# A change to a kernel

A Trainium2 kernel in Tile for eight cores. Each change is traced through the code before it is run; then its result is given, and at the end why.

## The inputs

From the reference program:

~~~python
D_MODEL = 2048
BATCH = 1
SEQ = 1024
DEPTH = 1
D_MIX = D_MODEL
SB_HEADS = 8
SB_HEAD_DIM = 128
SB_WIDTH = SB_HEADS * SB_HEAD_DIM
DF_HEADS = 8
DF_QK_DIM = 64
DF_V_DIM = 2 * DF_QK_DIM
DF_WIDTH = DF_HEADS * DF_V_DIM
ROPE_DIM = DF_QK_DIM // 4
ROPE_THETA = 500000.0
PLE_DIM = 256
Q_BLOCK = 128
NORM_EPS = 1e-6
SUBLN_EPS = 1e-5
LAMBDA_STD = 0.1
IN_SIZES = (SB_WIDTH, SB_WIDTH, SB_WIDTH, SB_WIDTH,
            DF_HEADS * 2 * DF_QK_DIM, DF_HEADS * 2 * DF_QK_DIM,
            DF_WIDTH, DF_WIDTH)
IN_COLS = sum(IN_SIZES)
kernel_name = "hybrid_stickbreak_diffattn_ple"
_drawn_inputs = setup_float32
def setup_float32(seed: int = 0) -> dict:
    key = jax.random.key(0)
    ks = jax.random.split(key, 16)
    f32 = jnp.float32
    nrm = lambda k, shape, scale: jax.random.normal(k, shape, f32) * scale
    return {
        "x": nrm(ks[0], (BATCH, SEQ, D_MODEL), 1.0),
        "p": nrm(ks[1], (DEPTH, BATCH, SEQ, PLE_DIM), 1.0),
        "norm_mix_g": 1.0 + nrm(ks[2], (DEPTH, D_MODEL), 0.02),
        "w_in": nrm(ks[3], (DEPTH, D_MODEL, IN_COLS), D_MODEL ** -0.5),
        "lambda_q1": nrm(ks[4], (DEPTH, DF_QK_DIM), LAMBDA_STD),
        "lambda_k1": nrm(ks[5], (DEPTH, DF_QK_DIM), LAMBDA_STD),
        "lambda_q2": nrm(ks[6], (DEPTH, DF_QK_DIM), LAMBDA_STD),
        "lambda_k2": nrm(ks[7], (DEPTH, DF_QK_DIM), LAMBDA_STD),
        "subln_g": 1.0 + nrm(ks[8], (DEPTH, DF_V_DIM), 0.02),
        "w_out": nrm(ks[9], (DEPTH, D_MIX, D_MODEL), D_MIX ** -0.5),
        "norm_ple_g": 1.0 + nrm(ks[10], (DEPTH, D_MODEL), 0.02),
        "w_ple_gate": nrm(ks[11], (DEPTH, D_MODEL, D_MODEL), D_MODEL ** -0.5),
        "w_ple_proj": nrm(ks[12], (DEPTH, PLE_DIM, D_MODEL), PLE_DIM ** -0.5),
        "norm_final_g": 1.0 + nrm(ks[13], (D_MODEL,), 0.02),
    }
def setup_float32(seed=0):
    import zlib
    import numpy as np
    out = dict(_drawn_inputs(seed))
    spreads = {}
    factors = {'norm_mix_g': 3.93,
     'lambda_k1': 6.312,
     'lambda_q2': 6.707,
     'subln_g': 69.371,
     'norm_ple_g': 200.0,
     'norm_final_g': 21.283,
     'p': 3.172,
     'w_ple_gate': 4.517,
     'w_ple_proj': 3.175}
    for name, (base, spread) in spreads.items():
        noise = np.random.default_rng([zlib.crc32(name.encode()), seed]).standard_normal(out[name].shape)
        drawn = base * np.exp(spread * noise) if base else spread * noise
        out[name] = __import__('jax').numpy.asarray(drawn.astype(out[name].dtype))
    for name, factor in factors.items():
        out[name] = (out[name] * factor).astype(out[name].dtype)
    return out
def setup_inputs():
    return {k: jnp.asarray(v).astype(jnp.bfloat16) for k, v in setup_float32(0).items()}
~~~

## The kernel

This version passes the check below. Parts that the changes do not touch are left out, as marked.

~~~python
import ml_dtypes
import numpy as np
import concourse.bass as bass
from concourse.libnrt import PhysicalAddress, get_dma_mask_from_physical, logical_to_physical_core_id
from concourse import mybir
F32 = mybir.dt.float32
BF16 = mybir.dt.bfloat16
F16 = mybir.dt.float16
AF = mybir.ActivationFunctionType
OP = mybir.AluOpType
AX = mybir.AxisListType
CORES = ("core_a", "core_b", "hbm")
S = 1024
D = 2048
NT = 8
KB = 16
# ... lines 17 to 22 left out
def _chip(arm):
# ... lines 24 to 27 left out
    free = {r: get_dma_mask_from_physical(arm.pa.phys, ph) for r, ph in enumerate(phys)}
# ... lines 29 to 33 left out
    for r in range(8):
        to.append((PhysicalAddress.from_phys(phys[r], node_id=node), masks[r]))
# ... lines 36 to 40 left out
def _rope_tables():
    inv = (500000.0 ** (-np.arange(0, 16, 2, dtype=np.float32) / 16.0)).astype(np.float32)
    ang = (np.arange(S, dtype=np.float32)[:, None] * inv[None, :]).astype(np.float32)
    c, s = np.cos(ang).T, np.sin(ang).T
    cos = np.ones((128, S), np.float32)
    sin = np.zeros((128, S), np.float32)
# ... lines 47 to 56 left out
def kernel(tc, ins, outs):
    nc = tc.nc
    x, p, w_in = ins["x"], ins["p"], ins["w_in"]
# ... lines 60 to 62 left out
    cos_d = nc.inline_tensor(cos_np, name="rope_cos")
    sin_d = nc.inline_tensor(sin_np, name="rope_sin")
# ... lines 65 to 67 left out
    tri_d = nc.inline_tensor(tri_np.astype(ml_dtypes.bfloat16), name="tri_tab")
    from contextlib import ExitStack
    with ExitStack() as st:
        big = st.enter_context(tc.tile_pool(name="big", bufs=1))
        con = st.enter_context(tc.tile_pool(name="con", bufs=1))
        tmp = st.enter_context(tc.tile_pool(name="tmp", bufs=2))
        sml = st.enter_context(tc.tile_pool(name="sml", bufs=4))
        psm = st.enter_context(tc.tile_pool(name="psm", bufs=2, space=bass.MemoryType.PSUM))
        K = 1024
        xT = [big.tile([128, S], BF16, name=f"xT{k}", tag=f"xT{k}", offset=k * 2 * K) for k in range(KB)]
        o = 32 * K
        wseg = {}
        for nm in ("sbk", "sbq", "dfk", "dfq", "sbg", "dfg"):
            wseg[nm] = big.tile([128, KB, 128], BF16, name="w" + nm, tag="w" + nm, offset=o)
            o += 4 * K
        wv = big.tile([128, KB, 256], BF16, name="wv", tag="wv", offset=o)
        o = 64 * K
        wo = [None] * KB
        for k in range(8):
            wo[k] = big.tile([128, D], BF16, name=f"wo{k}", tag=f"wo{k}", offset=o)
            o += 4 * K
        od = o
        xr = [big.tile([128, 2, S], BF16, name=f"xr{j}", tag=f"xr{j}", offset=od + (j % 4) * 4 * K) for j in range(8)]
        acc_a = big.tile([128, S], F32, name="acc_a", tag="acc_a", offset=od + 16 * K)
        acc_b = big.tile([128, S], F32, name="acc_b", tag="acc_b", offset=od + 20 * K)
        accb = big.tile([128, S], BF16, name="accb", tag="accb", offset=od + 24 * K)
        aoff = {}
        cur = 128 * K
        def at(nm, shape, dt, nbytes):
            nonlocal cur
            t = big.tile(shape, dt, name=nm, tag=nm, offset=cur)
            aoff[nm] = cur
            cur += nbytes
            return t
        def small(ap, shape, nm, dt=BF16, eng=None):
            t = con.tile(shape, dt, name=nm, tag=nm)
            (eng or nc.sync).dma_start(out=t[:], in_=ap)
            return t
        SEG = dict(sbq=0, sbk=1, sbv=2, sbg=3, dfq=4, dfk=5, dfv=6, dfg=7)
        w_r = w_in[0].rearrange("(kb p) n -> p kb n", p=128)
        def wsl(nm):
            return w_r[:, :, bass.ds(pid * 128 + SEG[nm] * 1024, 128)]
        gm_b = small(ins["norm_mix_g"][0].rearrange("(kb p) -> p kb", p=128), [128, KB], "gm_b", eng=nc.scalar)
        eye_f = small(eye_d[:, :], [128, 128], "eye_f", F32, nc.scalar)
        wst = []
        for j in range(8):
            if j % 2 == 0:
                for nm in ("sbk", "sbq"):
                    nc.sync.dma_start(out=wseg[nm][:, 2 * j:2 * j + 4, :], in_=wsl(nm)[:, 2 * j:2 * j + 4, :])
            nc.sync.dma_start_transpose(out=xr[j][:], in_=x[0, :, j * 256:(j + 1) * 256])
        nc.sync.dma_start(out=wv[:, :, 0:128], in_=wsl("sbv"))
        nc.sync.dma_start(out=wv[:, :, 128:256], in_=wsl("dfv"))
        for nm in ("dfk", "dfq"):
            nc.sync.dma_start(out=wseg[nm][:], in_=wsl(nm))
        cosT = big.tile([128, S], F32, name="cosT", tag="cosT", offset=od)
        sinT = big.tile([128, S], F32, name="sinT", tag="sinT", offset=od + 4 * K)
        wple = big.tile([128, 2, D], BF16, name="wple", tag="wple", offset=od + 24 * K)
        eye_b = con.tile([128, 128], BF16, name="eye_b")
        nc.vector.tensor_copy(eye_b[:], eye_f[:])
        gm = con.tile([128, KB], F32, name="gm")
        nc.vector.tensor_copy(gm[:], gm_b[:])
        ones = con.tile([128, 128], BF16, name="ones")
        nc.vector.memset(ones[:], 1.0)
        rstd = con.tile([128, NT], F32, name="rstd")
        qT = at("qT", [128, S], BF16, 2 * K)
        kT = at("kT", [128, S], BF16, 2 * K)
        sil_s = at("sil_s", [128, S], BF16, 2 * K)
        mix_s = at("mix_s", [128, S], BF16, 2 * K)
        rstd_bc = at("rstd_bc", [128, S], F32, 4 * K)
        qz = [at(f"qz{c}", [128, S], F16, 2 * K) for c in range(2)]
        kd = at("kd", [128, S], F16, 2 * K)
        sil_d = at("sil_d", [128, S], BF16, 2 * K)
        mix_d = at("mix_d", [128, S], BF16, 2 * K)
        v_sb = [at(f"v{t}", [128, 256], BF16, 512) for t in range(NT)]
        mhalf = con.tile([128, 1], F32, name="mhalf")
        nc.vector.memset(mhalf[:], -0.5)
        def rsqrt_pool(dst, ssum, n, eps):
            v = sml.tile([128, 1], F32, name="v", tag="v")
            nc.gpsimd.tensor_scalar(out=v[:], in0=ssum, scalar1=1.0 / n, scalar2=eps, op0=OP.mult, op1=OP.add)
            nc.gpsimd.tensor_tensor(out=dst, in0=v[:], in1=mhalf[:], op=OP.pow)
# ... lines 148 to 195 stand in the diff
            sg = tmp.tile([128, 512], F32, name="sg", tag="gs", bufs=3)
            nc.scalar.activation(sg[:], gs[:], AF.Tanh, scale=0.5)
            nc.gpsimd.tensor_scalar(out=gs[:], in0=gs[:], scalar1=0.5, scalar2=None, op0=OP.mult)
            nc.gpsimd.tensor_tensor(out=sg[:], in0=gs[:], in1=sg[:], op=OP.mult)
            nc.vector.tensor_tensor(out=dst[:, sl], in0=gs[:], in1=sg[:], op=OP.add)
        def proj_v(t):
            ps = psm.tile([128, 256], F32, name="pv", tag="p")
# ... lines 203 to 229 stand in the diff
                c1 = min(W, c0 + 512)
                nc.tensor.matmul(z[:, c0:c1], qT[:, i * 128:(i + 1) * 128], kT[:, c0:c1], start=True, stop=True)
            nb = tmp.tile([128, S], F32, name="nb", tag="f4")
            nc.scalar.activation(nb[:, 0:W], z[:, 0:W], AF.Tanh, scale=-0.5 * SB_SCALE)
            nc.vector.tensor_scalar(out=nb[:, 0:W], in0=nb[:, 0:W], scalar1=0.5, scalar2=0.5, op0=OP.mult, op1=OP.add)
            nc.gpsimd.affine_select(out=nb[:, i * 128:W], in_=nb[:, i * 128:W], pattern=[[-1, 128]],
                                    compare_op=OP.is_gt, fill=1.0, base=0, channel_multiplier=1)
            P = tmp.tile([128, S + 8], F32, name="P", tag="P")
# ... lines 238 to 258 stand in the diff
            nm = sml.tile([128, 2], F32, name="nm", tag="nm")
            for c in range(2):
                s = psm.tile([128, S], F32, name="s", tag="s")
                for c0 in range(0, W, 512):
                    c1 = min(W, c0 + 512)
                    last = c1 == W
# ... lines 265 to 283 stand in the diff
            ss = sml.tile([128, 1], F32, name="ss2", tag="ss")
            jk = tmp.tile([128, 128], F32, name="jk", tag="rb")
# ... lines 286 to 305 stand in the diff
        nc.sync.dma_start(out=sinT[:], in_=sin_d[:, :])
        lam_t = con.tile([128, 4, 64], BF16, name="lam_t")
        for n, nm in enumerate(("lambda_q1", "lambda_k1", "lambda_q2", "lambda_k2")):
            nc.sync.dma_start(out=lam_t[:, n, :], in_=ins[nm][:, :].to_broadcast([128, 64]))
        sub_b = small(ins["subln_g"][0].rearrange("(p o) -> p o", o=1), [128, 1], "sub_b")
        gsub = con.tile([128, 1], F32, name="gsub")
        nc.vector.tensor_scalar(out=gsub[:], in0=sub_b[:], scalar1=1.0 - LAMBDA_INIT, scalar2=None, op0=OP.mult)
        for nm in ("sbg", "dfg"):
            nc.sync.dma_start(out=wseg[nm][:], in_=wsl(nm))
        for k in range(8):
            nc.sync.dma_start(out=wo[k][:], in_=ins["w_out"][0, k * 128:(k + 1) * 128, :])
        nc.sync.dma_start(out=wple[:], in_=ins["w_ple_proj"][0].rearrange("(kb p) n -> p kb n", p=128))
        xl = con.tile([128, D], BF16, name="xl")
# ... lines 319 to 326 stand in the diff
                    me, to = _chip(arm)
                    cc.remote_dma_fused([
                        bass.RemoteDMATransfer(
                            dma_engine_mask=mask, srcs=[src[:, r * 128:(r + 1) * 128]],
# ... lines 331 to 336 stand in the diff
        for c in range(2):
            nc.vector.scalar_tensor_tensor(out=jl[:], in0=lam_t[:, 2 * c, :], scalar=1.0, in1=lam_t[:, 2 * c + 1, :],
                                           op0=OP.mult, op1=OP.mult, accum_out=d12[:, c:c + 1])
# ... lines 340 to 396 stand in the diff
        for cb in range(4):
            cs = slice(cb * 512, (cb + 1) * 512)
            for k in range(8):
                nc.tensor.matmul(acc[cb], rec_d[:, k, :], wo[8 + k][:, cs], start=False, stop=(k == 7))
            nc.vector.tensor_tensor(out=hh[:, cs], in0=acc[cb], in1=xl[:, cs], op=OP.add)
            hg = tmp.tile([128, 512], BF16, name="hg", tag="q0")
            nc.vector.tensor_tensor(out=hg[:], in0=hh[:, cs], in1=gple[:, cs], op=OP.mult)
            jk = tmp.tile([128, 512], F32, name="jk2", tag="gs", bufs=3)
            nc.scalar.activation(jk[:], hh[:, cs], AF.Square, accum_out=ss4[:, cb:cb + 1])
            tp = psm.tile([128, 4, 128], BF16, name="htp", tag="t", bufs=1)
            for j in range(4):
                nc.tensor.transpose(tp[:, j, :], hg[:, j * 128:(j + 1) * 128], eye_b[:])
            nc.scalar.activation(hT[:, cb * 4:(cb + 1) * 4, :], tp[:], AF.Copy)
        sst = con.tile([128, 1], F32, name="sst")
        nc.vector.reduce_sum(out=sst[:], in_=ss4[:], axis=AX.X)
        rple = con.tile([128, 1], F32, name="rple")
        rsqrt_pool(rple[:], sst[:], D, 1e-6)
        nc.gpsimd.tensor_scalar(out=rple[:], in0=rple[:], scalar1=0.5, scalar2=None, op0=OP.mult)
        gfin = big.tile([128, D], BF16, name="gfin", tag="gfin", offset=od)
        nc.sync.dma_start(out=gfin[:], in_=ins["norm_final_g"][:].rearrange("(o d) -> o d", o=1).to_broadcast([128, D]))
        g01 = psm.tile([128, 2, 512], F32, name="g01", tag="s")
        g23 = psm.tile([128, 2, 512], F32, name="g23", tag="s")
        gac = [g01[:, 0, :], g01[:, 1, :], g23[:, 0, :], g23[:, 1, :]]
        h2g = big.tile([128, D], F32, name="h2g", tag="h2g", offset=aoff["rstd_bc"])
        st4 = con.tile([128, 4], F32, name="st4")
        for cb in range(4):
            for k in range(8):
                nc.tensor.matmul(gac[cb], hT[:, k, :], wg[k][:, cb * 512:(cb + 1) * 512], start=(k == 0), stop=False)
        for cb in range(4):
            cs = slice(cb * 512, (cb + 1) * 512)
            for k in range(8, KB):
                nc.tensor.matmul(gac[cb], hT[:, k, :], wg[k][:, cs], start=False, stop=(k == KB - 1))
            sg = tmp.tile([128, 512], F32, name="sg2", tag="gs", bufs=3)
            nc.scalar.activation(sg[:], gac[cb], AF.Tanh, scale=rple[:])
            nc.vector.scalar_tensor_tensor(out=sg[:], in0=sg[:], scalar=1.0, in1=ple[:, cs], op0=OP.add, op1=OP.mult)
            nc.vector.tensor_tensor(out=hh[:, cs], in0=hh[:, cs], in1=sg[:], op=OP.add)
            jk = tmp.tile([128, 512], F32, name="jk3", tag="gs", bufs=3)
            nc.scalar.activation(jk[:], hh[:, cs], AF.Square, accum_out=st4[:, cb:cb + 1])
            nc.gpsimd.tensor_tensor(out=h2g[:, cs], in0=hh[:, cs], in1=gfin[:, cs], op=OP.mult)
        stt = con.tile([128, 1], F32, name="stt")
        nc.vector.reduce_sum(out=stt[:], in_=st4[:], axis=AX.X)
        rfin = con.tile([128, 1], F32, name="rfin")
        rsqrt_pool(rfin[:], stt[:], D, 1e-6)
# ... lines 440 to 445 stand in the diff
                me = arm.logical % 8
                if me:
                    pa, mask = _to_first(arm)
                    cc.remote_dma(every[:, me, :], res[:], remote_sem=cc.sems[0], pid=pa.pnc, routing_id=pa.rid,
                                  dma_engine_mask=mask)
                else:
                    cc.wait_entry_barrier(synchronizes=[every[:]])
                    n = 0
                    for r in range(1, 8):
                        ph = logical_to_physical_core_id(arm.logical + r, arm.node_id_4, trn_type="TRN2")
                        n += bin(get_dma_mask_from_physical(ph, arm.pa.phys)).count("1")
                    nc.sync.dma_start(out=out[0, 0:128, :], in_=res[:])
                    cc.wait_inc(cc.sems[0], n, acquire=[every[:]])
                    for r in range(1, 8):
                        nc.sync.dma_start(out=out[0, r * 128:(r + 1) * 128, :], in_=every[:, r, :])
~~~

## The check

Each version is built for the chip and then run in the instruction-level simulator with its race detector on. The run must end, and the outputs must be finite and agree with the reference within bounds. A version can fail by a data race, a semaphore race, a deadlock, NaN or inf, wrong values, a read of memory that it has not written, or a refusal by the build. The simulator fills memory that was never written with NaN and refuses most reads of bytes that still belong to an earlier tile. Tile gives a tile its slot at its first write; tiles of one tag take their slots in the order in which the code first writes them, while other ready work may be reordered; a deadlock over slots is found when the kernel is built.

## Change 1, to the kernel above

~~~diff
--- before.py
+++ after.py
@@ -148,48 +148,58 @@
         def startup():
             kps = psm.tile([128, S], F32, name="kps", tag="s")
             qps = psm.tile([128, S], F32, name="qps", tag="s")
+            sqs = []
             for kb in range(KB):
                 raw = xr[kb // 2][:, kb % 2, :]
                 nc.vector.tensor_scalar(out=xT[kb][:], in0=raw, scalar1=gm[:, kb:kb + 1], scalar2=None, op0=OP.mult)
-                own = kb in (1, 3, 5, 7, 9)
                 if kb < 2:
-                    nc.scalar.activation((acc_b if own else acc_a)[:], raw, AF.Square)
+                    nc.scalar.activation((acc_b if kb else acc_a)[:], raw, AF.Square)
                 else:
-                    sq = tmp.tile([128, S], BF16, name="sq", tag="w2", bufs=3)
+                    sq = tmp.tile([128, S], BF16, name="sq", tag="w2", bufs=4)
                     nc.scalar.activation(sq[:], raw, AF.Square)
-                    if own:
+                    if kb in (3, 5, 7, 9):
                         nc.gpsimd.tensor_tensor(out=acc_b[:], in0=acc_b[:], in1=sq[:], op=OP.add)
+                    elif kb < 12:
+                        nc.vector.tensor_tensor(out=acc_a[:], in0=acc_a[:], in1=sq[:], op=OP.add)
                     else:
-                        dst = accb if kb == KB - 1 else acc_a
-                        nc.vector.tensor_tensor(out=dst[:], in0=acc_a[:], in1=sq[:], op=OP.add)
-                if kb == 12:
-                    nc.vector.tensor_tensor(out=acc_a[:], in0=acc_a[:], in1=acc_b[:], op=OP.add)
+                        sqs.append(sq)
+                if kb == 13:
+                    nc.vector.tensor_tensor(out=accb[:], in0=acc_a[:], in1=acc_b[:], op=OP.add)
+                    sqs.append(accb)
                 for nm, ps in (("sbk", kps), ("sbq", qps)):
                     for h in range(2):
                         sl = slice(h * 512, (h + 1) * 512)
                         nc.tensor.matmul(ps[:, sl], wseg[nm][:, kb, :], xT[kb][:, sl], start=(kb == 0), stop=(kb == KB - 1))
+            fill(1.0)
             rc_ps = psm.tile([128, NT], F32, name="rc_ps", tag="av", bufs=1)
-            for t in range(NT):
-                nc.tensor.matmul(rc_ps[:, t:t + 1], accb[:, t * 128:(t + 1) * 128], ones[:, 0:1], start=True, stop=True)
+            for n, sq in enumerate(sqs):
+                for t in range(NT):
+                    nc.tensor.matmul(rc_ps[:, t:t + 1], sq[:, t * 128:(t + 1) * 128], ones[:, 0:1],
+                                     start=(n == 0 and t == 0), stop=(n == len(sqs) - 1))
+            fill(2.4)
             nc.vector.tensor_scalar(out=rstd[:], in0=rc_ps[:], scalar1=1.0 / D, scalar2=1e-6, op0=OP.mult, op1=OP.add)
             nc.gpsimd.tensor_tensor(out=rstd[:], in0=rstd[:], in1=mhalf[:].to_broadcast([128, NT]), op=OP.pow)
             for h in range(2):
                 sl = slice(h * 512, (h + 1) * 512)
-                rp = psm.tile([128, 512], F32, name="rp", tag="t", bufs=1)
+                rp = psm.tile([128, 512], F32, name="rp", tag="t" if h == 0 else "av", bufs=1)
                 for t in range(4):
                     nc.tensor.matmul(rp[:, t * 128:(t + 1) * 128], rstd[:, h * 4 + t:h * 4 + t + 1].to_broadcast([128, 128]),
                                      eye_f[:], start=True, stop=True)
                 nc.vector.tensor_copy(rstd_bc[:, sl], rp[:])
                 for ps, dst in ((kps, kT), (qps, qT)):
                     nc.vector.tensor_tensor(out=dst[:, sl], in0=ps[:, sl], in1=rstd_bc[:, sl], op=OP.mult)
-        def projT(nm, h):
+                fill(0.5)
+            fill(1.5)
+        later = []
+        def group(nm, h):
             ps = psm.tile([128, 512], F32, name="ps", tag="p")
             for kb in range(KB):
                 nc.tensor.matmul(ps[:], wseg[nm][:, kb, :], xT[kb][:, h * 512:(h + 1) * 512],
                                  start=(kb == 0), stop=(kb == KB - 1))
+                yield 0.263
             return ps
         def proj_gate(nm, h, dst):
-            ps = projT(nm, h)
+            ps = yield from group(nm, h)
             sl = slice(h * 512, (h + 1) * 512)
             gs = tmp.tile([128, 512], F32, name="gs", tag="gs", bufs=3)
             nc.vector.tensor_tensor(out=gs[:], in0=ps[:], in1=rstd_bc[:, sl], op=OP.mult)
@@ -203,27 +213,93 @@
             for kb in range(KB):
                 nc.tensor.matmul(ps[:], xT[kb][:, t * 128:(t + 1) * 128], wv[:, kb, :],
                                  start=(kb == 0), stop=(kb == KB - 1))
+                yield 0.131
             nc.scalar.activation(v_sb[t][:], ps[:], AF.Copy, scale=rstd[:, t:t + 1])
         def proj_rope(nm, h):
-            ps = projT(nm, h)
+            ps = yield from group(nm, h)
             sl = slice(h * 512, (h + 1) * 512)
             q0 = tmp.tile([128, 512], F16, name="q0", tag="q0")
             sc = DF_SCALE if nm == "dfq" else 1.0
             nc.vector.scalar_tensor_tensor(out=q0[:], in0=ps[:], scalar=sc, in1=rstd_bc[:, sl], op0=OP.mult, op1=OP.mult)
-            pr = psm.tile([128, 512], F32, name="pr", tag="p")
-            nc.tensor.matmul(pr[:], rot_b[:], q0[:], start=True, stop=True)
-            a = tmp.tile([128, 512], F32, name="ra", tag="gs", bufs=3)
-            nc.gpsimd.tensor_tensor(out=a[:], in0=q0[:], in1=cosT[:, sl], op=OP.mult)
-            b = tmp.tile([128, 512], F32, name="rbb", tag="gs", bufs=3)
-            nc.vector.tensor_tensor(out=b[:], in0=pr[:], in1=sinT[:, sl], op=OP.mult)
-            if nm == "dfq":
-                for c in range(2):
-                    r = slice(c * 64, c * 64 + 64)
-                    nc.gpsimd.tensor_tensor(out=qz[c][r, sl], in0=a[r, :], in1=b[r, :], op=OP.add)
-            else:
-                nc.gpsimd.tensor_tensor(out=kd[:, sl], in0=a[:], in1=b[:], op=OP.add)
+            def tail():
+                pr = psm.tile([128, 512], F32, name="pr", tag="p")
+                nc.tensor.matmul(pr[:], rot_b[:], q0[:], start=True, stop=True)
+                a = tmp.tile([128, 512], F32, name="ra", tag="gs", bufs=3)
+                nc.gpsimd.tensor_tensor(out=a[:], in0=q0[:], in1=cosT[:, sl], op=OP.mult)
+                b = tmp.tile([128, 512], F32, name="rbb", tag="gs", bufs=3)
+                nc.vector.tensor_tensor(out=b[:], in0=pr[:], in1=sinT[:, sl], op=OP.mult)
+                if nm == "dfq":
+                    for c in range(2):
+                        r = slice(c * 64, c * 64 + 64)
+                        nc.gpsimd.tensor_tensor(out=qz[c][r, sl], in0=a[r, :], in1=b[r, :], op=OP.add)
+                else:
+                    nc.gpsimd.tensor_tensor(out=kd[:, sl], in0=a[:], in1=b[:], op=OP.add)
+            later.append([6, tail])
+        ple = con.tile([128, D], BF16, name="ple")
+        def embed():
+            ptp = psm.tile([128, 2, 128], BF16, name="ptp", tag="t", bufs=1)
+            for k in range(2):
+                nc.tensor.transpose(ptp[:, k, :], p_s[:, k * 128:(k + 1) * 128], eye_b[:])
+            pT = con.tile([128, 2, 128], BF16, name="pT")
+            nc.scalar.activation(pT[:], ptp[:], AF.Copy)
+            def rest():
+                for cb in range(4):
+                    pq = psm.tile([128, 512], F32, name="pq", tag="p")
+                    for k in range(2):
+                        nc.tensor.matmul(pq[:], pT[:, k, :], wple[:, k, cb * 512:(cb + 1) * 512], start=(k == 0), stop=(k == 1))
+                    nc.scalar.activation(ple[:, cb * 512:(cb + 1) * 512], pq[:], AF.Copy, scale=0.5)
+            later.append([10, rest])
+            yield 0.2
+        def out_s(cb):
+            if cb < 2:
+                acc[cb] = psm.tile([128, 512], F32, name=f"acc{cb}", tag="p")[:]
+            elif cb == 2:
+                both = psm.tile([128, 2, 512], F32, name="acc23", tag="s")
+                acc[2], acc[3] = both[:, 0, :], both[:, 1, :]
+            for k in range(8):
+                nc.tensor.matmul(acc[cb], rec_s[:, k, :], wo[k][:, cb * 512:(cb + 1) * 512], start=(k == 0), stop=False)
+                yield 0.263
+        def sb_gate():
+            yield from proj_gate("sbg", 0, sil_s)
+            yield from proj_gate("sbg", 1, sil_s)
+        def df_gate():
+            yield from proj_gate("dfg", 0, sil_d)
+            yield from proj_gate("dfg", 1, sil_d)
+        acc = [None] * 4
+        streams = [(f"v{t}", proj_v(t)) for t in range(4)]
+        streams += [("dfk0", proj_rope("dfk", 0)), ("dfq0", proj_rope("dfq", 0))]
+        streams += [(f"v{t}", proj_v(t)) for t in range(4, 8)]
+        streams += [("dfk1", proj_rope("dfk", 1)), ("dfq1", proj_rope("dfq", 1))]
+        streams += [("sbg", sb_gate()), ("embed", embed()), ("dfg", df_gate())]
+        done = set()
+        sent = []
+        def step():
+            nm, g = streams[0]
+            try:
+                cost = next(g)
+            except StopIteration:
+                streams.pop(0)
+                done.add(nm)
+                return 0.0
+            for e in later:
+                e[0] -= 1
+            while later and later[0][0] <= 0:
+                later.pop(0)[1]()
+            return cost
+        debt = [0.0]
+        def fill(us):
+            debt[0] += us
+            while debt[0] > 0 and streams:
+                debt[0] -= step()
+        def need(*names):
+            for nm in names:
+                while nm not in done:
+                    debt[0] -= step()
+        def flush():
+            while later:
+                later.pop(0)[1]()
         av_all = big.tile([128, S], F32, name="av_all", tag="av_all", offset=od + 12 * K)
-        def sb_tile(i):
+        def sb_a(i):
             W = (i + 1) * 128
             z = psm.tile([128, S], F32, name="z", tag="s")
             for c0 in range(0, W, 512):
@@ -238,21 +314,29 @@
             nc.vector.memset(P[:, W:W + 1], 1.0)
             nc.vector.tensor_tensor_scan(out=P[:, 0:W][:, ::-1], data0=nb[:, 0:W][:, ::-1],
                                          data1=zero[:, 0:1].to_broadcast([128, W]), initial=1.0, op0=OP.mult, op1=OP.add)
-            w = tmp.tile([128, S], BF16, name="w", tag="w2", bufs=3)
+            w = tmp.tile([128, S], BF16, name="w", tag="w2", bufs=4)
             (nc.gpsimd if i % 2 else nc.vector).tensor_tensor(out=w[:, 0:W], in0=P[:, 1:W + 1], in1=P[:, 0:W], op=OP.subtract)
+            yield
             tp = psm.tile([128, S], BF16, name="tp", tag="t", bufs=1)
             for j in range(i + 1):
                 nc.tensor.transpose(tp[:, j * 128:(j + 1) * 128], w[:, j * 128:(j + 1) * 128], eye_b[:])
-            wT = tmp.tile([128, S], BF16, name="wT", tag="w2", bufs=3)
+            wT = tmp.tile([128, S], BF16, name="wT", tag="w2", bufs=4)
             nc.scalar.activation(wT[:, 0:W], tp[:, 0:W], AF.Copy)
+            need(f"v{i}")
+            yield
             av = psm.tile([128, 128], F32, name="av", tag="av", bufs=1)
             for j in range(i + 1):
                 nc.tensor.matmul(av[:], v_sb[j][:, 0:128], wT[:, j * 128:(j + 1) * 128], start=(j == 0), stop=(j == i))
             nc.vector.tensor_copy(av_all[:, i * 128:(i + 1) * 128], av[:])
+            yield
         def sb_finish(i):
             sl = slice(i * 128, (i + 1) * 128)
             nc.gpsimd.tensor_tensor(out=mix_s[:, sl], in0=av_all[:, sl], in1=sil_s[:, sl], op=OP.mult)
-        def df_tile(i):
+        def df_a(i):
+            need("dfk0", "dfq0", *(("dfk1", "dfq1") if i > 3 else ()))
+            fill(1.6)
+            if later:
+                flush()
             W = (i + 1) * 128
             pp = tmp.tile([128, 2, S], BF16, name="pp", tag="f4")
             sm = sml.tile([128, 2], F32, name="sm", tag="sm")
@@ -265,19 +349,24 @@
                     nc.tensor.matmul(s[:, c0:c1], qz[c][:, i * 128:(i + 1) * 128], kd[:, c0:c1], start=True, stop=not last)
                     if last:
                         nc.tensor.matmul(s[:, i * 128:W], eye_b[:], tri_b[:], start=False, stop=True)
+                if c == 0:
+                    fill(0.5)
                 nc.vector.tensor_reduce(out=nm[:, c:c + 1], in_=s[:, 0:W], axis=AX.X, op=OP.max, negate=True)
                 nc.scalar.activation(pp[:, c, 0:W], s[:, 0:W], AF.Exp, bias=nm[:, c:c + 1], accum_out=sm[:, c:c + 1])
             rc = sml.tile([128, 2], F32, name="rc", tag="rc")
             nc.vector.reciprocal(rc[:], sm[:])
             rr = sml.tile([128, 1], F32, name="rr", tag="rr")
             nc.vector.scalar_tensor_tensor(out=rr[:], in0=sm[:, 0:1], scalar=nlam[:, 0:1], in1=rc[:, 1:2], op0=OP.mult, op1=OP.mult)
-            a = tmp.tile([128, S], BF16, name="a", tag="w2", bufs=3)
+            a = tmp.tile([128, S], BF16, name="a", tag="w2", bufs=4)
             nc.vector.scalar_tensor_tensor(out=a[:, 0:W], in0=pp[:, 1, 0:W], scalar=rr[:, 0:1], in1=pp[:, 0, 0:W], op0=OP.mult, op1=OP.add)
+            yield
             tp = psm.tile([128, S], BF16, name="tp", tag="t", bufs=1)
             for j in range(i + 1):
                 nc.tensor.transpose(tp[:, j * 128:(j + 1) * 128], a[:, j * 128:(j + 1) * 128], eye_b[:])
-            aT = tmp.tile([128, S], BF16, name="aT", tag="w2", bufs=3)
+            aT = tmp.tile([128, S], BF16, name="aT", tag="w2", bufs=4)
             nc.scalar.activation(aT[:, 0:W], tp[:, 0:W], AF.Copy)
+            need(f"v{i}")
+            yield
             av = psm.tile([128, 128], F32, name="av", tag="av", bufs=1)
             for j in range(i + 1):
                 nc.tensor.matmul(av[:], aT[:, j * 128:(j + 1) * 128], v_sb[j][:, 128:256], start=(j == 0), stop=(j == i))
@@ -286,20 +375,19 @@
             nc.scalar.activation(jk[:], av[:], AF.Square, scale=rc[:, 0:1], accum_out=ss[:])
             r2 = sml.tile([128, 1], F32, name="r2", tag="r2")
             rsqrt_pool(r2[:], ss[:], 128, 1e-5)
-            on = tmp.tile([128, 128], BF16, name="on", tag="on", bufs=8)
-            df_on[i] = on
-            nc.vector.tensor_scalar(out=on[:], in0=av[:], scalar1=rc[:, 0:1], scalar2=r2[:], op0=OP.mult, op1=OP.mult)
+            nc.vector.tensor_scalar(out=mix_d[:, i * 128:(i + 1) * 128], in0=av[:], scalar1=rc[:, 0:1], scalar2=r2[:], op0=OP.mult, op1=OP.mult)
+            yield
         def df_finish(i):
             tq = psm.tile([128, 128], BF16, name="tq", tag="av", bufs=1)
-            on = df_on[i]
-            nc.tensor.transpose(tq[:], on[:], eye_b[:])
             sl = slice(i * 128, (i + 1) * 128)
+            nc.tensor.transpose(tq[:], mix_d[:, sl], eye_b[:])
             nc.vector.scalar_tensor_tensor(out=mix_d[:, sl], in0=tq[:], scalar=gsub[:, 0:1], in1=sil_d[:, sl], op0=OP.mult, op1=OP.mult)
         zero = con.tile([128, 1], F32, name="zero")
         nc.gpsimd.memset(zero[:], 0.0)
         for c in range(2):
             nc.gpsimd.memset(qz[c][:], 0.0)
-        startup()
+        rec_s = con.tile([128, 8, 128], BF16, name="rec_s")
+        rec_d = con.tile([128, 8, 128], BF16, name="rec_d")
         rot_b = small(rot_d[:, :], [128, 128], "rot_b", F16)
         tri_b = small(tri_d[:, :], [128, 128], "tri_b")
         nc.sync.dma_start(out=cosT[:], in_=cos_d[:, :])
@@ -319,8 +407,6 @@
         nc.sync.dma_start(out=xl[:], in_=x[0, bass.ds(pid * 128, 128), :])
         p_s = small(p[0, 0], [128, 256], "p_s")
         gple = small(ins["norm_ple_g"][:, :].to_broadcast([128, D]), [128, D], "gple")
-        rec_s = con.tile([128, 8, 128], BF16, name="rec_s")
-        rec_d = con.tile([128, 8, 128], BF16, name="rec_d")
         def a2a(dst, src):
             with tc.collective(replica_groups=GROUPS, shared_outs=[dst[:]], sems=1) as cc:
                 for arm in tc.SwitchCoreId([mybir.EngineType.Pool], n=256):
@@ -331,6 +417,9 @@
                             dsts=[bass.Dst(dst[:, me, :], rid=pa.rid, pnc=pa.pnc, write_sem=cc.sems[0].sem)])
                         for r, (pa, mask) in enumerate(to)])
                 cc.wait_inc(cc.sems[0], 16, acquire=[dst[:]])
+        manual = tc.manual_schedule(engines={mybir.EngineType.PE})
+        manual.__enter__()
+        startup()
         nlam = con.tile([128, 1], F32, name="nlam")
         d12 = con.tile([128, 2], F32, name="d12")
         jl = con.tile([128, 64], F32, name="jl")
@@ -340,57 +429,43 @@
         e12 = con.tile([128, 2], F32, name="e12")
         nc.scalar.activation(e12[:], d12[:], AF.Exp)
         nc.vector.scalar_tensor_tensor(out=nlam[:], in0=e12[:, 1:2], scalar=-LAMBDA_INIT, in1=e12[:, 0:1], op0=OP.add, op1=OP.subtract)
-        df_on = {}
-        for i in range(4):
-            proj_v(i)
-            sb_tile(i)
-        proj_rope("dfk", 0)
-        proj_rope("dfq", 0)
-        for i in range(4):
-            proj_v(i + 4)
-            sb_tile(i + 4)
-            df_tile(i)
-        proj_rope("dfk", 1)
-        proj_rope("dfq", 1)
-        df_tile(4)
-        df_tile(5)
-        proj_gate("sbg", 0, sil_s)
-        proj_gate("sbg", 1, sil_s)
+        seq = [("s", 0), ("s", 1), ("s", 2), ("s", 3), ("d", 0), ("s", 4), ("d", 1), ("s", 5), ("d", 2), ("s", 6),
+               ("d", 3), ("s", 7), ("d", 7), ("d", 6), ("d", 5), ("d", 4)]
+        amount = [3.6] * 4 + [2.0] * 8 + [4.4] * 4 + [2.0] * 2
+        live = []
+        for n in range(len(seq) + 2):
+            f = amount[n]
+            if n < len(seq):
+                kind, i = seq[n]
+                g = (sb_a if kind == "s" else df_a)(i)
+                live.append(g)
+                next(g)
+            fill(f * 0.4)
+            if n >= 2:
+                next(live[n - 2])
+                fill(f * 0.3)
+                next(live[n - 2])
+            fill(f * 0.3)
+            if "sbg" in done and n > 13 and not sent:
+                sent.append(1)
+                for i in range(NT):
+                    sb_finish(i)
+                a2a(rec_s, mix_s)
+                streams.extend((f"o{c}", out_s(c)) for c in range(4))
+        need("dfg")
+        flush()
+        fill(2.2)
         for i in range(NT):
-            sb_finish(i)
-        a2a(rec_s, mix_s)
-        df_tile(6)
-        df_tile(7)
-        for h in range(2):
-            proj_gate("dfg", h, sil_d)
-            for i in range(h * 4, h * 4 + 4):
-                df_finish(i)
+            df_finish(i)
         a2a(rec_d, mix_d)
+        need("o0", "o1", "o2", "o3")
         for k in range(8, 16):
             wo[k] = big.tile([128, D], BF16, name=f"wo{k}", tag=f"wo{k}", offset=od + (k - 8) * 4 * K)
-        order = [8, 9, 10, 11, 12, 13, 14, 15]
-        ptp = psm.tile([128, 2, 128], BF16, name="ptp", tag="t", bufs=1)
-        for k in range(2):
-            nc.tensor.transpose(ptp[:, k, :], p_s[:, k * 128:(k + 1) * 128], eye_b[:])
-        pT = con.tile([128, 2, 128], BF16, name="pT")
-        nc.vector.tensor_copy(pT[:], ptp[:])
-        ple = con.tile([128, D], BF16, name="ple")
-        for cb in range(4):
-            pq = psm.tile([128, 512], F32, name="pq", tag="p")
-            for k in range(2):
-                nc.tensor.matmul(pq[:], pT[:, k, :], wple[:, k, cb * 512:(cb + 1) * 512], start=(k == 0), stop=(k == 1))
-            nc.scalar.activation(ple[:, cb * 512:(cb + 1) * 512], pq[:], AF.Copy, scale=0.5)
-        for k in order:
-            nc.sync.dma_start(out=wo[k][:], in_=ins["w_out"][0, k * 128:(k + 1) * 128, :])
         wg = [big.tile([128, D], BF16, name=f"wg{k}", tag=f"wg{k}", offset=(k * 4 + 32) % 64 * K) for k in range(KB)]
-        for k in range(KB):
-            nc.sync.dma_start(out=wg[k][:], in_=ins["w_ple_gate"][0, k * 128:(k + 1) * 128, :])
-        acc01 = [psm.tile([128, 512], F32, name=f"acc{c}", tag="p") for c in range(2)]
-        acc23 = psm.tile([128, 2, 512], F32, name="acc23", tag="s")
-        acc = [acc01[0][:], acc01[1][:], acc23[:, 0, :], acc23[:, 1, :]]
-        for cb in range(4):
-            for k in range(8):
-                nc.tensor.matmul(acc[cb], rec_s[:, k, :], wo[k][:, cb * 512:(cb + 1) * 512], start=(k == 0), stop=False)
+        for w_, k in [(wo, 12), (wo, 13), (wo, 10), (wg, 0), (wg, 1), (wo, 14), (wo, 15), (wo, 8), (wo, 9), (wg, 2), (wg, 3),
+                      (wg, 6), (wg, 7), (wo, 11), (wg, 4), (wg, 5)] + [(wg, k) for k in range(8, 16)]:
+            src = ins["w_out" if w_ is wo else "w_ple_gate"]
+            nc.sync.dma_start(out=w_[k][:], in_=src[0, k * 128:(k + 1) * 128, :])
         hT = big.tile([128, KB, 128], BF16, name="hT", tag="hT", offset=aoff["kd"])
         hh = big.tile([128, D], F32, name="hh", tag="hh", offset=aoff["qT"])
         ss4 = con.tile([128, 4], F32, name="ss4")
@@ -440,6 +515,7 @@
         res = big.tile([128, D], BF16, name="res", tag="res", offset=aoff["kd"] + 4 * K)
         nc.vector.tensor_scalar(out=res[:, 0:1024], in0=h2g[:, 0:1024], scalar1=rfin[:], scalar2=None, op0=OP.mult)
         nc.scalar.activation(res[:, 1024:2048], h2g[:, 1024:2048], AF.Copy, scale=rfin[:])
+        manual.__exit__(None, None, None)
         every = big.tile([128, 8, D], BF16, name="every", tag="every", offset=64 * K)
         with tc.collective(replica_groups=GROUPS, shared_outs=[every[:]], sems=1) as cc:
             for arm in tc.SwitchCoreId([mybir.EngineType.Pool, mybir.EngineType.SP], n=256):
~~~

### Trace

1. The diff, hunk by hunk.
   - `startup`: squares 12..15 are kept in `sqs`. `accb` is now written at kb 13, tag `w2` grows to 4, `rc_ps` accumulates five terms, `fill(...)` calls are inserted, and the second `rp` moves to tag `av`.
   - Projections become generators that yield costs. Rope tails and the embedding's second half go through `later`.
   - `streams`, `step`, `fill`, `need` and `flush` are new.
   - Tiles become three-stage generators. `on` is dropped and `mix_d` is used in place.
   - `startup()` moves below the constant DMAs, `rec_s` and `rec_d` move up, and a manual order is set for PE.
   - The main loop is driven by `seq` and `amount`, and the DMA order of `wo` and `wg` is new.

2. Squares. kb 0 goes to `acc_a` and kb 1 to `acc_b`. kb 2, 4, 6, 8, 10, 11 add into `acc_a`, and 3, 5, 7, 9 into `acc_b`. kb 12 and 13 are appended, then `accb`, then 14 and 15. Every kb is counted once. Four `sq` tiles are live together, and `bufs=4` holds them.

3. Does `start=(n == 0 and t == 0)` spoil the columns of `rc_ps`? The Trainium skill's PSUM page says that a first matmul clears the bits of the whole 2 KiB bank, and that a later matmul without that flag overwrites where the bit is clear. At n=0, column 0 starts and columns 1..7 overwrite. For n=1..4 each column adds. `rc_ps` has the only `av` buffer, so nothing else touches that bank. The accumulation is sound.

4. What do the fills inside `startup` issue? `streams[0]` is `proj_v(0)`, which yields 0.131 after each of 16 matmuls. After the sixteenth, one more `next` runs `nc.scalar.activation(v_sb[t][:], ps[:], AF.Copy, scale=rstd[:, t:t + 1])` and ends the generator.
   - `fill(1.0)`: debt 1.0. Seven steps leave 0.083 and the eighth leaves -0.048. Eight matmuls are out.
   - `fill(2.4)`: debt 2.352. Eight more steps (kb 8..15) leave 1.304, still above 0. The seventeenth `next` therefore emits the activation and returns 0.0. Then v1 starts and takes ten steps: nine leave 0.125, the tenth -0.006.

   So v0's activation is issued during `fill(2.4)`.

5. Who has written `rstd` by then? It is declared by `rstd = con.tile([128, NT], F32, name="rstd")`. Its first write is `nc.vector.tensor_scalar(out=rstd[:], in0=rc_ps[:], ...)`, and that line stands directly after `fill(2.4)`. No printed line writes `rstd` earlier. The only other writer is the `pow` on the line after.

   Could scheduling rescue this? Dependencies come from the access history in code order, so the activation sees no earlier writer. The later `tensor_scalar` becomes a write after a read, which orders the write behind the activation and not before it. A tile gets its slot at its first write, so the scale operand names a tile that has no data yet. On every schedule, v0's 128 rows would be scaled by bytes never written. This failure is certain.

6. Does the same happen to later tiles? After the `rstd` lines come `fill(0.5)` twice and `fill(1.5)`. v1 ends there, with `rstd` written. Only v0 is hit. Its reader is the `av` matmul over `v_sb[0]` in every tile, so all rows would depend on it.

7. What does moving `startup()` do to the fixed offsets? `cosT` at `od` overlaps `xr[0]` and `xr[4]`, and `sinT` overlaps `xr[1]` and `xr[5]`. Their DMAs now precede the reads of `xr` in code. The slot can be held back until those tiles are released, while the reads in `startup` are ready work that does not need `cosT`. No failure follows from the printed lines.

8. `wple` is 8 KiB at `od + 24 * K`, and `accb` is 2 KiB at the same offset. The `wple` DMA now precedes the first write of `accb` in code. If it takes the bytes first, `accb` needs the release of `wple`, which needs the `pq` matmuls of `embed`. In the manual PE order those follow the `rc_ps` matmuls, which read `accb`. That is a cycle. Does it close on every schedule? The DMA has no data dependency, but it sits behind many sync DMAs, some of which wait on `xr`. The Trainium skill does not say when it would be issued relative to kb 13. A deadlock is possible here, even likely, but it rests on scheduling.

9. `w2` in the main loop: at trip n, w(n), w(n-1) and w(n-2) are live, then the transposed copy of n-2 is made. That is four tiles in four slots, and the copy of n-3 has already been consumed. It fits.

10. Is `sent` ever set? Work up to the end of `sbg` is 16.8 + 16.8 + 8.4 = 42.0. Fills up to n=13 give 5.9 from `startup`, about 37 from `amount` (the first two trips skip 0.3 of theirs) and 12.6 from six `df_a` calls, so about 55. `sbg` is done by n=14, `o0`..`o3` join the streams, and `need("o0", ...)` does not run out of streams.

11. `acc0` and `acc1` take both `p` slots, but `embed` and `dfg` stand before `out_s` in the streams and `later` has been drained by then. `acc23` takes one `s` slot, and the remaining `s` tiles can use the other in turn.

12. `df_finish` transposes a slice of `mix_d` into `tq` and then overwrites that slice. The vector operation reads `tq`, which depends on the transpose, so the in-place write is ordered. The transpose's input and its PSUM output are both BF16, which that page allows.

13. Weighing. Step 5 holds on every schedule: an ACT instruction uses `rstd[:, 0:1]` as its scale before any instruction has written it. Step 8 may become a slot deadlock at the build, but it depends on the order in which two first writes are placed. NaN in the outputs would only be a consequence of the unwritten read, which is refused or seen first. The forecast is a failure by a read of memory never written, with deadlock as the second candidate.

Verdict before the run: it reads memory that it has not written, or goes out of bounds (chance of passing: 4 in 100).

### Result

The version deadlocked.

~~~text
concourse.bass_interp.DeadlockException: Deadlock detected!
Tile P_556 (needed by I-557, InstMemset from kernel.py::314) is waiting for a slot of tag 'P' (without tag= or offset=, a tile's tag is its name) of pool 'tmp' (bufs=2); all of that tag's slots are held by P_498, P_534.
Tile accb_152 (needed by I-353, InstTensorTensor from kernel.py::167) is waiting for a slot of tag 'accb' (without tag= or offset=, a tile's tag is its name) of pool 'big' (bufs=1); live tiles on the bytes of that tag's free slots: wple_179.
Tile wo12_1946 (needed by I-1966, InstDMACopy from kernel.py::468) is waiting for a slot of tag 'wo12' (without tag= or offset=, a tile's tag is its name) of pool 'big' (bufs=1); live tiles on the bytes of that tag's free slots: acc_a_150.
Tile wo13_1947 (needed by I-1967, InstDMACopy from kernel.py::468) is waiting for a slot of tag 'wo13' (without tag= or offset=, a tile's tag is its name) of pool 'big' (bufs=1); live tiles on the bytes of that tag's free slots: acc_b_151.
Tile wo15_1949 (needed by I-1972, InstDMACopy from kernel.py::468) is waiting for a slot of tag 'wo15' (without tag= or offset=, a tile's tag is its name) of pool 'big' (bufs=1); live tiles on the bytes of that tag's free slots: wple_179.
Tile wo8_1942 (needed by I-1973, InstDMACopy from kernel.py::468) is waiting for a slot of tag 'wo8' (without tag= or offset=, a tile's tag is its name) of pool 'big' (bufs=1); live tiles on the bytes of that tag's free slots: cosT_177.
Tile wo9_1943 (needed by I-1974, InstDMACopy from kernel.py::468) is waiting for a slot of tag 'wo9' (without tag= or offset=, a tile's tag is its name) of pool 'big' (bufs=1); live tiles on the bytes of that tag's free slots: sinT_178.
Tile wg2_1952 (needed by I-1975, InstDMACopy from kernel.py::468) is waiting for a slot of tag 'wg2' (without tag= or offset=, a tile's tag is its name) of pool 'big' (bufs=1); live tiles on the bytes of that tag's free slots: wdfk_129.
[cut]
~~~

## Trying a fix

Step 8 found this fault. The message confirms it: `accb_152`, needed by I-353 at line 167, waits on `wple_179`. First writes on overlapping bytes keep code order, so the cycle is certain. The PE order holds back the later tiles. `accb` needs other bytes; step 5's `rstd` read needs moving too.

~~~diff
--- before.py
+++ after.py
@@ -91,5 +91,5 @@
         acc_a = big.tile([128, S], F32, name="acc_a", tag="acc_a", offset=od + 16 * K)
         acc_b = big.tile([128, S], F32, name="acc_b", tag="acc_b", offset=od + 20 * K)
-        accb = big.tile([128, S], BF16, name="accb", tag="accb", offset=od + 24 * K)
+        accb = big.tile([128, S], BF16, name="accb", tag="accb", offset=od + 8 * K)
         aoff = {}
         cur = 128 * K
@@ -177,7 +177,7 @@
                     nc.tensor.matmul(rc_ps[:, t:t + 1], sq[:, t * 128:(t + 1) * 128], ones[:, 0:1],
                                      start=(n == 0 and t == 0), stop=(n == len(sqs) - 1))
-            fill(2.4)
             nc.vector.tensor_scalar(out=rstd[:], in0=rc_ps[:], scalar1=1.0 / D, scalar2=1e-6, op0=OP.mult, op1=OP.add)
             nc.gpsimd.tensor_tensor(out=rstd[:], in0=rstd[:], in1=mhalf[:].to_broadcast([128, NT]), op=OP.pow)
+            fill(2.4)
             for h in range(2):
                 sl = slice(h * 512, (h + 1) * 512)
~~~

At `od + 8 * K` only `xr[2]` and `xr[6]` come before `accb`. Their last reads, at kb 5 and kb 13, precede its write, and `wo10` comes later. `cosT`, `sinT` and `av_all` lie beside it. Moving `fill(2.4)` below the two `rstd` writes leaves the PE order and the debt unchanged, and gives v0's activation its writer. The remaining risk is a second slot or value fault in the long manual order, hidden so far by this stop. Chance of passing: 77 in 100.

The patched version stopped with an error in the simulator.

~~~text
concourse.bass_interp.WorkerFailure: Worker process crashed during simulation: 1 (exit code 1), 2 (exit code 1), 3 (exit code 1), 4 (exit code 1), 5 (exit code 1), 6 (exit code 1), 7 (exit code 1), 8 (exit code 1)
Worker 1 raised RuntimeError: I-415: start=False matmul into rc_ps_381 outside an open accumulation group in that PSUM bank (none started, already stopped, or the data belongs to another group): missing start=True?
(The other workers' errors are in this exception's `raised`, and on stderr.)
~~~

### A second try, on top of the first

The first fault is gone: the build ends, and the simulator shows another fault that it hid. Names and instructions appear to share one counter. After `accb`'s I-353 come four matmuls of kb 13, seven numbers each for kb 14 and 15, and nine for `fill(1.0)`, its tile `pv` included; the next is `rc_ps_381`. Its matmuls begin at I-382, so n=4, t=0 is I-414 and n=4, t=1 is I-415, the one named. The change's `stop=(n == len(sqs) - 1)` closes the bank's group at I-414, and seven columns still have to add. Step 3 weighed only the start flag. The repair here keeps the one group open until its last matmul. A start per column would clear the other columns' bits. The other printed groups stop once per bank, at their last matmul.

~~~diff
--- before.py
+++ after.py
@@ -176,5 +176,5 @@
                 for t in range(NT):
                     nc.tensor.matmul(rc_ps[:, t:t + 1], sq[:, t * 128:(t + 1) * 128], ones[:, 0:1],
-                                     start=(n == 0 and t == 0), stop=(n == len(sqs) - 1))
+                                     start=(n == 0 and t == 0), stop=(n == len(sqs) - 1 and t == NT - 1))
             nc.vector.tensor_scalar(out=rstd[:], in0=rc_ps[:], scalar1=1.0 / D, scalar2=1e-6, op0=OP.mult, op1=OP.add)
             nc.gpsimd.tensor_tensor(out=rstd[:], in0=rstd[:], in1=mhalf[:].to_broadcast([128, NT]), op=OP.pow)
~~~

Now only n=0, t=0 starts the bank and only n=4, t=7 stops it, so all 40 matmuls lie in one open group. Columns 1 to 7 at n=0 were accepted in the last run, as the simulator came as far as I-415. Flags alone change, with no order or space. The remaining risk is a later fault in the attention stages or the exchanges, which no run has yet reached. Chance of passing: 85 in 100.

The patched version passed the check.

The run confirms that with `accb` moved and one stop per group the kernel passes the check; the patched version was not run on a chip. The patch cures the deadlock and gives up no part of the change. No run tested the `fill(2.4)` move alone. Try 2's "The other printed groups stop once per bank" is false: each of the four `rp` matmuls of a bank starts and stops its own group.

## Why change 1 failed

Tiles placed by offset that overlap keep their first writes in code order, each waiting for the last use of the earlier tiles on its bytes. Before the change `startup()` stood above the `wple` DMA, so `accb` came first on the shared bytes and `wple` waited for the `rc_ps` matmuls, which closes no cycle.

The second fault has its own rule. For matmuls such as these, whose outputs cover all 128 partitions and which set only `start` and `stop`, the simulator takes one with `start=False` only inside an open accumulation group of that PSUM bank, and a stop closes the group for the whole bank, not for one column. Before the change every `rc_ps` matmul had both flags set, so no group had to stay open. By the Trainium skill's PSUM page the last-matmul flag has no observable effect on hardware: for this second fault the edit changes what the check accepts, not the sums on a chip.

On a chip. The build stops while the instructions are being ordered, so no program exists and nothing reaches a chip.

The trace in hindsight. Step 8 found the cycle but left it open: "it rests on scheduling". Overlapping tiles keep their first writes in code order, so the DMA's place above `startup()` decides it, whatever the delay in the sync queue.

Step 13 then ranked step 5 first. The check text says that a deadlock over slots is found when the kernel is built, so it precedes any simulated read.

Step 5's reading of the code order holds: `fill(2.4)` emits the activation of v0 before any write of `rstd`. No run shows how the check would report it, since the first try moved the line together with `accb`.

Step 3 is right on the start flag and the sums, but its "The accumulation is sound" passed over `stop=(n == len(sqs) - 1)`, which the simulator refused. The sums in steps 4 and 10 recount correctly.

To carry over. When a change moves work past a DMA that first writes a tile at a shared fixed offset, list who holds those bytes at that point and whether the holder's last reader stands, in a manual engine order, behind the tile that needs them. A slot cycle is found at the build, so rank it above a fault that only the simulator can meet. When columns of one PSUM bank accumulate together, in matmuls whose outputs cover all 128 partitions and which set only `start` and `stop`, check the stop flag as well as the start flag: one start at the first matmul, one stop at the last.
